# A change to a kernel

A Trainium2 kernel in Tile. Each change is traced through the code before it is run; then its result is given, and at the end why.

## The inputs

From the reference program:

~~~python
D_MODEL = 1024
BATCH = 1
SEQ = 512
DEPTH = 1
MLA_HEADS = 8
MLA_Q_LORA = 256
MLA_KV_LORA = 128
MLA_NOPE = 64
MLA_ROPE = 32
MLA_V = 64
MLA_QK = MLA_NOPE + MLA_ROPE
MLA_WIDTH = MLA_HEADS * MLA_V
ROPE_THETA = 10000.0
FOX_HEADS = 8
FOX_HEAD_DIM = 64
FOX_WIDTH = FOX_HEADS * FOX_HEAD_DIM
Q_BLOCK = 128
IN_SPLIT_SIZES = (MLA_Q_LORA, MLA_KV_LORA, MLA_ROPE, FOX_WIDTH, FOX_WIDTH, FOX_WIDTH, FOX_HEADS, D_MODEL, D_MODEL)
IN_COLS = MLA_Q_LORA + MLA_KV_LORA + MLA_ROPE + 3 * FOX_WIDTH + FOX_HEADS + 2 * D_MODEL
N_EXPERTS = 64
N_GROUPS = 8
TOPK_GROUPS = 4
TOP_K = 6
D_EXPERT = 256
D_SHARED = 256
ROUTED_SCALE = 2.5
EXPERT_BLOCK = 128
N_MOD = 6
NORM_EPS = 1e-6
NEG_INF = -1e30
HEAD_DIM = 64
H_NSA = 4
H_DIL = 6
H_SB = 6
DIL_PAIRS = ((128, 1), (512, 4), (2048, 16))
N_DIL_GROUPS = len(DIL_PAIRS)
H_PER_DIL = H_DIL // N_DIL_GROUPS
CMP_LEN = 32
CMP_STRIDE = 16
CMP_HIDDEN = 128
SEL_BLOCK = 64
SEL_TOPK = 16
WIN_NSA = 512
D_FF = 4 * D_MODEL
RMS_EPS = 1e-6
def setup_inputs(seed=0):
    out = dict(first_inputs(seed))
    for name, value in second_inputs(seed + 1).items():
        if name != "x":
            out[name + "_2"] = value
    return out
def setup_inputs(seed=0):
    import zlib
    import numpy as np
    out = dict(_drawn_inputs(seed))
    spreads = {}
    factors = {'g_mix_norm': 3.141,
     'g_q_lat': 8.0,
     'g_kv_lat': 6.682,
     'norm_mix_2': 4.624,
     'norm_mlp_2': 3.387,
     'qk_gain_nsa_2': 8.0,
     'qk_gain_dil_2': 8.0,
     'cmp_pe_2': 2.871}
    for name, (base, spread) in spreads.items():
        noise = np.random.default_rng([zlib.crc32(name.encode()), seed]).standard_normal(out[name].shape)
        drawn = base * np.exp(spread * noise) if base else spread * noise
        out[name] = jnp.asarray(drawn.astype(out[name].dtype))
    for name, factor in factors.items():
        out[name] = (out[name] * factor).astype(out[name].dtype)
    return out
~~~

## The kernel

This version passes the check below. Parts that the changes do not touch are left out, as marked.

~~~python
import math
from contextlib import ExitStack
from itertools import chain, islice
import numpy as np
import concourse.bass as bass
import concourse.tile as tile
from concourse import mybir
from concourse.bass import ds
from concourse._compat import with_exitstack
F32 = mybir.dt.float32
F32R = mybir.dt.float32r
BF = mybir.dt.bfloat16
# ... lines 13 to 15 left out
OP = mybir.AluOpType
AX = mybir.AxisListType
T, D, NCH = 512, 1024, 4
KC = D // 128
NEG = -1e30
EPS = 1e-6
def const_table():
# ... lines 23 to 39 left out
    for g, (w, r) in enumerate(((128, 1), (512, 4), (2048, 16))):
# ... lines 41 to 46 left out
        self.hi, self.lo = hi, lo
class Kern:
    def __init__(self, ctx, tc, I, out):
        self.ctx, self.tc, self.nc, self.I, self.out = ctx, tc, tc.nc, I, out
# ... lines 51 to 53 left out
        self.ps = ctx.enter_context(tc.tile_pool(name="ps", bufs=1, space=bass.MemoryType.PSUM))
    RAW, HALF = 2048, 1024
    NHI, NLO = 3, 3
    def raw(self, n):
        return self.rp.tile([128, self.RAW], F32, name="raw", bufs=self.nraw)[:, :n]
    def hilo(self, n):
        hi = self.wp.tile([128, self.HALF], F32R, name="whi", bufs=self.NHI)[:, :n]
        lo = self.wp.tile([128, self.HALF], F32R, name="wlo", bufs=self.NLO)[:, :n]
        return hi, lo
    def acc(self, name="acc"):
        return self.ps.tile([128, 512], F32, name=name, tag="acc", bufs=4)
    def sps(self, name="s"):
        return self.ps.tile([128, 512], F32, name=name, tag="s", bufs=2)
    def tps(self, name="t"):
        return self.ps.tile([128, 512], F32, name=name, tag="t", bufs=2)
    def split(self, src, hi, lo):
        self.nc.scalar.activation(hi, src, AF.Copy)
        return self.nc.vector.tensor_tensor(lo, src, hi.bitcast(F32), op=OP.subtract)
# ... lines 72 to 74 left out
    def pe(self, d):
        if self.chain is not None:
            if self.chain:
                self.order(self.chain[-1], d)
            self.chain = [d]
        return d
    def load_w(self, w, c0, n, k0=0, nk=KC):
        r = self.raw(nk * n).rearrange("p (k n) -> p k n", n=n)
        self.nc.sync.dma_start(r, w.rearrange("(k p) n -> p k n", p=128)[:, k0:k0 + nk, c0:c0 + n])
        return r
    def split_w(self, r, after=None):
        _, nk, n = r.shape
        hi, lo = self.hilo(nk * n)
        hi = hi.rearrange("p (k n) -> p k n", n=n)
        lo = lo.rearrange("p (k n) -> p k n", n=n)
        d = self.split(r, hi, lo)
        if after is not None:
            self.order(after, d)
        return Split(hi, lo)
    def mm3(self, out, lh, ll, rh, rl, start, stop):
        mm = self.nc.tensor.matmul
        mm(out, lh, rh, start=start, stop=False)
        mm(out, lh, rl, start=False, stop=False)
        mm(out, ll, rh, start=False, stop=stop)
    def stream(self, w, c0, n, nk=KC, k0=0):
        r = self.load_w(w, c0, n, k0, nk)
        h = min(nk, self.HALF // n)
        parts = [self.split_w(r[:, j:j + h]) for j in range(0, nk, h)]
        class B:
            def hi(_, k, s):
                return parts[k // h].hi[:, k % h, s]
            def lo(_, k, s):
                return parts[k // h].lo[:, k % h, s]
        return B()
    def proj(self, out, wb, s, act, nk=KC, ts=slice(None)):
        for k in range(nk):
            self.mm3(out[:, ts], wb.hi(k, s), wb.lo(k, s), act.hi[:, k, ts], act.lo[:, k, ts],
                     start=(k == 0), stop=(k == nk - 1))
    def proj_parts(self, out, wb, s, act):
        for k in range(KC):
            self.mm3(out, wb.hi(k, s), wb.lo(k, s), act.hi[:, k, :], act.lo[:, k, :], start=(k == 0), stop=(k == KC - 1))
# ... lines 116 to 119 left out
    def consts(self, between=()):
        between = iter(between)
        nc, keep, I = self.nc, self.keep, self.I
        self.cst = keep.tile([128, 8], F32, name="cst")
        nc.sync.dma_start(self.cst, I["cst"][:, :8])
        with self.tc.tile_pool(name="cs", bufs=1) as tp:
# ... lines 126 to 133 left out
            self.before = keep.tile([128, 128], BF, name="before")
# ... lines 135 to 144 left out
        at = 0
# ... lines 146 to 151 left out
        for _ in between:
# ... lines 153 to 161 left out
    def mod_load(self, half, k2):
        r = self.raw(2048).rearrange("p (k g n) -> p k g n", k=2, g=2)
# ... lines 164 to 168 left out
    def mod_first(self, pool, half, p):
        nc, I = self.nc, self.I
        if half == 0:
            self.condb = pool.tile([128, KC, 32], F32, name="condb")
            self.nc.scalar.activation(self.condb, self.cond[:, :, None].to_broadcast([128, KC, 32]), AF.Copy)
        for g in range(2):
            nc.tensor.matmul(p[32 * g:32 * g + 32], self.ones[0:1, 0:32], self.brow[:, 2 * g + half, :], start=True, stop=False)
        for k2 in range(4):
            r = self.modr.pop(0) if self.modr else list(self.mod_load(half, k2))[0]
            for u in range(2):
                k = 2 * k2 + u
                for g in range(2):
                    self.mod_last = nc.tensor.matmul(p[32 * g:32 * g + 32], self.condb[:, k, :], r[:, u, g, :],
                                                     start=False, stop=(k == KC - 1))
# ... lines 183 to 192 left out
        nc, I = self.nc, self.I
# ... lines 194 to 211 left out
    def rsqrt(self, y, ms, t):
# ... lines 213 to 215 left out
        for _ in range(3):
# ... lines 217 to 219 left out
    def rstd(self, srcs, st, scr, width=D, after=None):
        nc, n = self.nc, len(srcs)
        for j, src in enumerate(srcs):
# ... lines 223 to 229 left out
    def softmax_p(self, wk, s_ps, n):
# ... lines 231 to 233 left out
        P = wk.tile([128, 512], F32, name="P", tag="P", bufs=4)
# ... lines 235 to 246 left out
    def run(g):
        for _ in g:
            pass
    @staticmethod
    def mix(g, *fs):
        f = chain(*fs)
        for _ in g:
            next(f, None)
        Kern.run(f)
    def causal_pair(self, wk, qs, ks, vs, o):
        nc = self.nc
        PTs = []
        for hs in range(2):
            PT = wk.tile([128, 4, 512], F32, name="PT", tag="PT", bufs=2)
            PTs.append(PT)
            for i in range(NCH):
                n = (i + 1) * 128
                s = self.sps()
                nc.tensor.matmul(s[:, :n], qs[hs][:, i * 128:n], ks[hs][:, :n], start=True, stop=False)
# ... lines 266 to 292 left out
            kk = pool.tile([128, 512], F32, name="kk", tag="w2k", bufs=4)
# ... lines 294 to 308 left out
    def phase_a(self, ffn):
        nc, tc, I = self.nc, self.tc, self.I
# ... lines 311 to 313 left out
        hp = right.enter_context(tc.tile_pool(name="ah", bufs=1, side="right"))
        hT = Split(hp.tile([128, KC, T], F32R, name="hh", tag="hh"), hp.tile([128, KC, T], F32R, name="hl", tag="hl"))
# ... lines 316 to 324 left out
        def early():
            for k2 in range(2):
                for g, r in enumerate(self.mod_load(0, k2)):
# ... lines 328 to 350 left out
        def lat_w(j):
            if j not in lws:
                lws[j] = self.split_w(lraw[j // 2][:, 2 * (j % 2):2 * (j % 2) + 2])
# ... lines 354 to 360 left out
        def h_cols(half, p):
# ... lines 362 to 366 left out
            for j in range(4):
# ... lines 368 to 377 left out
                self.split(f, hT.hi[:, k, :], hT.lo[:, k, :])
# ... lines 379 to 382 left out
        def latents(half):
            for kk in range(4 * half, 4 * half + 4):
                wb, k = lat_w(kk // 2), kk % 2
                for c in range(NCH):
                    cc = slice(c * 128, (c + 1) * 128)
                    self.mm3(ps[c][:, :NL], hT.hi[:, kk, cc], hT.lo[:, kk, cc], wb.hi[:, k], wb.lo[:, k],
                             kk == 0, kk == KC - 1)
# ... lines 390 to 396 left out
        ps = [self.acc() for _ in range(NCH)]
# ... lines 398 to 403 left out
        def fox_qk(g, parts=(0, 1), bank=self.acc):
            for tl, base, row in [((fqt, 416, 64), (fkt, 928, 65))[j] for j in parts]:
                wb = self.stream(w, base + g * 256, 256)
                for j in range(2):
# ... lines 408 to 411 left out
                    yield from self.proj_parts(p, wb, slice(j * 128, (j + 1) * 128), hT)
# ... lines 413 to 417 left out
        lts = [unit("lat") for _ in range(2)]
        class Lat:
            def __getitem__(_, i):
# ... lines 421 to 423 left out
        for c in range(NCH):
            nc.scalar.activation(lat[:, c, 0:256], ps[c][:, 0:256], AF.Square, accum_out=ls[:, c:c + 1])
            nc.scalar.activation(lat[:, c, 256:384], ps[c][:, 256:384], AF.Square, accum_out=ls[:, 4 + c:5 + c])
# ... lines 427 to 432 left out
        for c in range(NCH):
            nc.vector.tensor_scalar(lat[:, c, 0:256], ps[c][:, 0:256], ls[:, 16 + c:17 + c], None, op0=OP.mult)
            nc.scalar.activation(lat[:, c, 256:384], ps[c][:, 256:384], AF.Copy, scale=ls[:, 20 + c:21 + c])
            nc.scalar.activation(lat[:, c, 384:416], ps[c][:, 384:416], AF.Copy)
            nc.vector.tensor_tensor(lf[:, c, :], ps[c][:, 416:424], bf, op=OP.add)
        for j, (o, jo, gn, gj) in enumerate(((qlat, 0, "g_q_lat", 0), (qlat, 1, "g_q_lat", 1), (kvlat, 0, "g_kv_lat", 0))):
# ... lines 439 to 497 left out
        hi, lo = self.hilo(1024)
# ... lines 499 to 505 left out
        for pr in range(4):
            g = pr // 2
            if pr % 2 == 0:
                px = self.sps("px")
                for k in range(2):
                    s = slice(768 + g * 128, 768 + (g + 1) * 128)
                    self.mm3(px, wqs[k].hi[:, s], wqs[k].lo[:, s], qlat.hi[:, k, :], qlat.lo[:, k, :], k == 0, k == 1)
# ... lines 513 to 515 left out
            for u in range(2):
# ... lines 517 to 519 left out
                for k in range(2):
                    s = slice(h * 96, (h + 1) * 96)
                    self.mm3(p[:96], wqs[k].hi[:, s], wqs[k].lo[:, s], qlat.hi[:, k, :], qlat.lo[:, k, :],
# ... lines 523 to 530 left out
            self.mm3(p, khv.hi[:, s], khv.lo[:, s], kvlat.hi[:, 0, :], kvlat.lo[:, 0, :], True, True)
# ... lines 532 to 538 left out
            if pr % 2:
                v_t.append(unit("vm").rearrange("p a (b n) -> p (a b) n", n=256))
                for c in range(NCH):
                    p = self.acc()
                    cc = slice(c * 128, (c + 1) * 128)
                    s = slice(512 + g * 256, 512 + (g + 1) * 256)
                    self.mm3(p[:, :256], kvlat.hi[:, 0, cc], kvlat.lo[:, 0, cc], khv.hi[:, s], khv.lo[:, s], True, True)
                    nc.scalar.activation(v_t[g][:, c, :], p[:, :256], AF.Copy)
        om = Split(ap.tile([128, 4, T], F32R, name="omh", tag="o0"), ap.tile([128, 4, T], F32R, name="oml", tag="o1"))
        of = Split(ap.tile([128, 4, T], F32R, name="ofh", tag="o2"), ap.tile([128, 4, T], F32R, name="ofl", tag="o3"))
# ... lines 549 to 554 left out
        def fox_v(g):
            wb = self.stream(w, 1440 + g * 256, 256)
            fv = unit("fv").rearrange("p a (b n) -> p (a b) n", n=256)
            fvt.append(fv)
            for c in range(NCH):
                p = self.acc()
                cc = slice(c * 128, (c + 1) * 128)
                for k in range(KC):
                    self.mm3(p[:, :256], hT.hi[:, k, cc], hT.lo[:, k, cc], wb.hi(k, ar), wb.lo(k, ar),
                             k == 0, k == KC - 1)
# ... lines 565 to 570 left out
        def gates(b):
            t = unit("gt")
            gt.append(t)
            wb = self.stream(w, 1960 + b * 256, 256)
            for j in range(2):
                p = self.acc()
                yield from self.proj_parts(p, wb, slice(j * 128, (j + 1) * 128), hT)
# ... lines 578 to 586 left out
        def mod_some(n):
            for _ in range(n):
# ... lines 589 to 599 left out
        mg = Split(hp.tile([128, KC, T], F32R, name="mgh", tag="hh"), hp.tile([128, KC, T], F32R, name="mgl", tag="hl"))
# ... lines 601 to 621 left out
        xr = self.xres
        with tc.tile_pool(name="wo", bufs=1, side="right") as wo:
            mgate = wo.tile([128, D], F32, name="mgate")
            for half in range(2):
                ps = [self.acc() for _ in range(4)]
                for kk in range(KC):
                    if kk % 2 == 0:
                        r = self.load_w(I["w_out"][0], 0, D, kk, 2)
                    if half == 0 and kk == 4:
                        self.rowcast(mgate, self.modd[0:1, :])
                        for i in range(NCH):
                            nc.sync.dma_start(xr[:, i, :], I["x"][0, i * 128:(i + 1) * 128, :])
# ... lines 634 to 639 left out
                    wb = self.split_w(r[:, kk % 2:kk % 2 + 1])
                    for c in range(2):
                        cc = slice((2 * half + c) * 128, (2 * half + c + 1) * 128)
                        for n in range(2):
                            s = slice(n * 512, (n + 1) * 512)
                            self.mm3(ps[2 * c + n], mg.hi[:, kk, cc], mg.lo[:, kk, cc], wb.hi[:, 0, s], wb.lo[:, 0, s],
                                     kk == 0, kk == KC - 1)
                for c in range(2):
                    for n in range(2):
                        s = slice(n * 512, (n + 1) * 512)
                        f = wo.tile([128, 512], F32, name="of", bufs=2)
                        nc.vector.tensor_tensor(f, ps[2 * c + n], mgate[:, s], op=OP.mult)
                        x = xr[:, 2 * half + c, s]
# ... lines 653 to 673 left out
    E = 64
# ... lines 675 to 686 left out
    def parts(self, p):
        a, out = 0, []
        for j, n in enumerate(self.kind(p)[0]):
# ... lines 690 to 692 left out
    def experts(self, p):
        share, ranks, _ = self.kind(p)
        return [j for j in range(len(share)) if ranks is None or ranks[j] is not None]
    def open_head(self):
# ... lines 697 to 700 left out
        hp = self.hp = self.hd.enter_context(self.tc.tile_pool(name="bh", bufs=1))
# ... lines 702 to 705 left out
        self.wro = hp.tile([128, KC, self.E], F32, name="wro")
        self.wsg = hp.tile([128, KC, 256], F32, name="wsg")
        self.wsu = hp.tile([128, KC, 256], F32, name="wsu")
        self.h2T = hp.tile([128, KC, T], F32, name="h2T")
# ... lines 710 to 713 left out
    def ffn_norm(self, half):
        nc, hp, hT = self.nc, self.hp, self.h2T
        xr = [self.xres[:, 2 * half + c, :] for c in range(2)]
# ... lines 717 to 719 left out
        rs = self.rstd(xr, st, lambda j: scr)
        for c in range(2):
            i = 2 * half + c
            h2 = np_.tile([128, D], F32, name="h2", bufs=2)
            nc.vector.scalar_tensor_tensor(h2, xr[c], rs[c], self.af, op0=OP.mult, op1=OP.mult)
            nc.vector.tensor_tensor(h2, h2, self.shf, op=OP.add)
            nc.sync.dma_start(self.h2d[i * 128:(i + 1) * 128, :], h2)
            for h in range(2):
# ... lines 728 to 733 left out
                if h:
                    nc.vector.tensor_copy(hT[sl], t4)
                else:
                    nc.scalar.activation(hT[sl], t4, AF.Copy)
# ... lines 738 to 757 left out
    def route(self, h):
        nc, hp, hT, E = self.nc, self.hp, self.h2T, self.E
        cs = slice(2 * h, 2 * h + 2)
        sco, M, cho, gs = (t[:, cs] for t in (self.sco, self.M, self.cho, self.gs))
        pl = self.sps("lg")
        for c in range(2):
            for k in range(KC):
                self.routed = nc.tensor.matmul(pl[:, c * E:(c + 1) * E], hT[:, k, (2 * h + c) * 128:(2 * h + c + 1) * 128], self.wro[:, k],
                                 start=(k == 0), stop=(k == KC - 1))
# ... lines 767 to 789 left out
        nc.vector.tensor_copy(self.Mb[:, cs], M)
# ... lines 791 to 796 left out
    def gu(self, h):
# ... lines 798 to 801 left out
        if t < self.NP + self.NX:
            return self.raw(2048)
        return self.spare()
    def last(self):
        return self.rp.tile([128, self.RAW], F32, name="raws")
# ... lines 807 to 812 left out
    def spare(self):
        return self.ep.tile([128, self.RAW], F32, name="rawl", bufs=self.NY)
    def load_gu(self, r, sel, e, h):
        r = r.rearrange("p (u k n) -> p u k n", u=2, k=4)
        for u, name in enumerate(("w_exp_gate", "w_exp_up")):
# ... lines 818 to 850 left out
    def slots_T(self, xg):
        nc, ep = self.nc, self.ep
        xT = ep.tile([128, KC, 128], F32, name="xT", bufs=2)
# ... lines 854 to 863 left out
    def expert_h(self, parts, xT, gate, name="hs"):
        nc, ep = self.nc, self.ep
        pg = self.acc()
        for kk in range(KC):
            for a, b, ws in parts:
                self.pe(nc.tensor.matmul(pg[a:b].rearrange("p (u n) -> p u n", u=2), xT[:, kk, a:b], ws[kk // 4][:, kk % 4], start=(kk == 0), stop=(kk == KC - 1)))
# ... lines 870 to 873 left out
    def hidden_T(self, hs):
# ... lines 875 to 878 left out
        hT = ep.tile([128, 2, 128], F32, name="hT")
        nc.scalar.activation(hT, t[:, :256].rearrange("p (j n) -> p j n", j=2), AF.Copy)
        return hT
    def expert_out(self, parts, hT, y=None):
        nc, ep = self.nc, self.ep
        y = y or Split(ep.tile([128, D], F32R, name="yh"), ep.tile([128, D], F32R, name="yl"))
        for h in range(2):
            p = self.acc()
            s = slice(h * 512, (h + 1) * 512)
            for j in range(2):
                for a, b, ws in parts:
                    self.pe(nc.tensor.matmul(p[a:b], hT[:, j, a:b], ws[2 + j][:, s], start=(j == 0), stop=(j == 1)))
# ... lines 891 to 898 left out
    def combine(self, done, cs=range(NCH)):
        nc, xr = self.nc, self.xres
        for c in cs:
            for h in range(2):
                p = self.acc()
                s = slice(h * 512, (h + 1) * 512)
                for i, (S, y) in enumerate(done):
                    l = S[:, c * 128:(c + 1) * 128]
                    self.pe(nc.tensor.matmul(p, l, y.hi[:, s], start=(i == 0), stop=False))
                    self.pe(nc.tensor.matmul(p, l, y.lo[:, s], start=False, stop=(i == len(done) - 1)))
                nc.vector.tensor_tensor(xr[:, c, s], xr[:, c, s], p, op=OP.add)
    def phase_b(self):
        nc, tc, I = self.nc, self.tc, self.I
        xr, hT, hp = self.xres, self.h2T, self.hp
        E, STAT, NB, NS, NF = self.E, self.STAT, self.NB, self.NS, self.NF
        bwx = ExitStack()
        self.rp, self.nraw = bwx.enter_context(tc.tile_pool(name="bw", bufs=1, side="right")), self.NX
        rt = bwx.enter_context(tc.tile_pool(name="rt", bufs=1, side="right"))
        wd = self.last().rearrange("p (k n) -> p k n", k=2)
        nc.sync.dma_start(wd, I["w_sh_down"][0].rearrange("(k p) n -> p k n", p=128))
        def load_fixed(p):
            es = self.FIXED[p]
            loads[p] = {j: [None] * 4 for j in range(len(es))}
            for h in range(2):
                for j, e in enumerate(es):
# ... lines 924 to 929 left out
        def shared(h):
            ts = slice(256 * h, 256 * h + 256)
            for t, name in ((self.wsg, "g"), (self.wsu, "u")):
                p = self.acc()
                for j in range(2):
                    for k in range(KC):
                        d = nc.tensor.matmul(p[:, j * 256:(j + 1) * 256], t[:, k, j * 128:(j + 1) * 128], hT[:, k, ts],
                                             start=(k == 0), stop=(k == KC - 1))
# ... lines 938 to 940 left out
                if name == "g":
                    nc.scalar.activation(hsT[:, :, ts], p, AF.Silu)
                else:
                    nc.vector.tensor_tensor(hsT[:, :, ts], hsT[:, :, ts], p, op=OP.mult)
        loads = {}
        load_fixed(0)
        hsT = rt.tile([128, 2, T], F32, name="hsT")
# ... lines 948 to 965 left out
        for n, _, ranks in self.KINDS:
            for j, a in enumerate(ranks or ()):
# ... lines 968 to 973 left out
        for c in range(NCH):
            o_ = pp[:, c * E:(c + 1) * E]
            for cc in range(c):
                nc.tensor.matmul(o_, self.onesb, Mb[:, cc, :], start=(cc == 0), stop=False)
# ... lines 978 to 1003 left out
        for j, src in enumerate((key, cnr)):
# ... lines 1005 to 1008 left out
        P = hp.tile([64, NS, NB], F32, name="P")
        nc.vector.tensor_scalar(P, self.ranks, cc_[:, 2:3], None, op0=OP.is_equal)
        for p, es in enumerate(self.FIXED):
            for i, e in enumerate(es):
# ... lines 1013 to 1028 left out
        for p, es in enumerate(self.FIXED):
# ... lines 1030 to 1035 left out
        for n, share, _ in self.KINDS:
            for i, a in enumerate(share):
# ... lines 1038 to 1053 left out
        slot, pgate = perm
# ... lines 1055 to 1078 left out
        nc.gpsimd.tensor_tensor(wd, wd, self.gff[:, None, :].to_broadcast([128, 2, D]), op=OP.mult)
        load_fixed(1)
        self.hd.close()
        ex = ExitStack()
        self.ep = ep = ex.enter_context(tc.tile_pool(name="be", bufs=1))
# ... lines 1084 to 1089 left out
        def tiles(p):
            ws, parts = loads.pop(p), self.parts(p)
            n = min(b - a for a, b, _ in parts)
            return [(o, o + n, ws.get(j, ws[0])) for a, b, j in parts for o in range(a, b, n)]
        ks = [list(range(p, p + n)) for p, n in zip(np.cumsum([0] + [k[0] for k in self.KINDS]).tolist(), [k[0] for k in self.KINDS])]
        seq = ks[0][:]
        for i, p in enumerate(ks[2] + ks[3] + ks[5]):
            seq.append(p)
            if i % 2 == 0 and 2 <= i <= 10:
                seq += [ks[1].pop(0), ks[4].pop(0)]
        assert sorted(seq) == list(range(NB))
        due, todo = {}, seq[STAT:]
        n = 2
        while todo:
            p = todo[0]
            q = next(e for e in np.cumsum([k[0] for k in self.KINDS]).tolist() if p < e)
            bs = list(range(p, min(p + n, q)))
            todo = [t for t in todo if t not in bs]
            due.setdefault(seq.index(p) - (7 if seq.index(p) > 9 else 4), []).append(bs)
            n = 3
        stream, ngu, ndn = [], self.NP + self.NX + self.NY, self.NHI + self.NLO + self.ND
        ug, ud = [], []
        for i, p in enumerate(seq):
            es = self.experts(p)
            for h in range(2):
                for j in es:
                    t = len(ug)
                    free = -1 if t < ngu else 2 * ug[t - ngu]
                    ug.append(i)
                    if i >= STAT:
                        stream.append((max(free, 2 * i - 4), free, 2 * i, len(stream), p, j, h))
            for j in es:
                for k in range(2):
                    t = len(ud)
                    free = -1 if t < ndn else 2 * ud[t - ndn] + 1
                    ud.append(i)
                    if i >= STAT:
                        stream.append((max(free, 2 * i - 3), free, 2 * i + 1, len(stream), p, j, 2 + k))
        last = {0: -1, 1: -1}
        for n, (at, *r) in enumerate(stream):
            last[r[-1] > 1] = at = max(at, last[r[-1] > 1])
            stream[n] = (at, *r)
        stream.sort()
        ids_of = {}
        def issue(now):
            while stream and stream[0][1] <= now:
                p, j, h = stream.pop(0)[-3:]
                if (p, j) not in ids_of:
                    ld, (e,) = nc.values_load_multi_w_load_instructions(
                        ids[0:1, j * NB + p:j * NB + p + 1], engines=[mybir.EngineType.SP], min_val=0, max_val=E - 1)
                    if len(ends) > 2:
                        self.order(ends[-3], ld[0])
                    ids_of[p, j] = e
                e, w = ids_of[p, j], loads.setdefault(p, {}).setdefault(j, [None] * 4)
                if h < 2:
                    w[h] = self.load_gu(self.gu(h), dyn, e, h)
# ... lines 1146 to 1152 stand in the diff
        for d in sorted(k for k in due if k < 0):
            for bs in due.pop(d):
# ... lines 1155 to 1160 stand in the diff
            more = nc.values_load(late[0:1, n2:], min_val=0, max_val=n2)
            with tc.If(more > 0):
                with tc.For_i(0, more) as q:
                    j = nc.values_load(late[0:1, ds(q, 1)], min_val=0, max_val=n2 - 1)
                    c4 = ep.tile([128, NCH], F32, name="c4")
                    p4 = ep.tile([128, NCH, 6], BF, name="p4")
                    lj = ep.tile([128, 1], F32, name="lj")
                    nc.vector.tensor_copy(lj, lim2[:, ds(j, 1)])
                    nc.vector.tensor_copy(c4, slot[:, :, ds(j, 1)].rearrange("p c o -> p (c o)"))
                    nc.vector.tensor_scalar(c4, c4, lj, None, op0=OP.subtract)
                    nc.vector.tensor_copy(p4, pay[:, :, ds(j, 1), :].rearrange("p c o f -> p (c o) f"))
                    ne = nc.values_load(cnt[0:1, ds(j, 1)], min_val=-T, max_val=T)
                    e = nc.values_load(ids[0:1, ds(j, 1)], min_val=0, max_val=E - 1)
                    for b in range(NCH):
                        with tc.If(ne > 128 * b):
                            if b:
                                nc.vector.tensor_scalar(c4, c4, -128.0, None, op0=OP.add)
                            o1 = ep.tile([128, 1], I32, name="o_tok")
                            o2 = ep.tile([128, 1], F32, name="o_tokf")
                            o3 = ep.tile([128, 1], F32, name="o_gate")
                            self.run(self.slot_info(ep, 1, [(0, 128, c4[:, :, None], lambda c, j: p4[:, c, :])], (o1, o2, o3)))
                            xg = xo[:, :D]
                            nc.gpsimd.memset(xg, 0.0)
                            self.gather(xg, o1)
                            xT = self.slots_T(xg)
                            w = [self.load_gu(go[h], dyn, e, h) for h in range(2)]
                            w += [self.load_down(od[:, k * D:(k + 1) * D], dyn, e, k) for k in range(2)]
                            parts = [(0, 128, w)]
                            hs = self.expert_h(parts, xT, o3, "ho")
                            self.combine([(self.pick(o2), self.expert_out(parts, self.hidden_T(hs)))])
        def up(xT, p):
            parts = tiles(p)
            return parts, self.expert_h(parts, xT, gate[:, p:p + 1])
        nxt = None
        self.chain = []
        for i, p in enumerate(seq):
            infos = [info(bs) for bs in due.get(i, [])]
            for g in infos[:1]:
                next(g)
            if nxt is None:
                nxt = up(xT, p)
            (parts, hs), nxt = nxt, None
            if i == NB - 2:
                self.combine(done)
                done = []
                self.chain = None
                overflow()
                self.chain = []
            issue(2 * i)
            if i + 3 < NB:
                q = seq[i + 3]
                self.gather(xgs[i % 3], tok[:, q:q + 1])
            if i + 1 < NB:
                xT = self.slots_T(xgs[(i + 1) % 3])
                if i + 1 >= NB - 1:
                    nxt = up(xT, seq[i + 1])
            y = None
            if i == NB - 1:
                y = self.hold.tile([128, self.RAW], F32, name="rawh", bufs=self.NP).bitcast(F32R)
                y = Split(y[:, :D], y[:, D:])
            if done and i < NB - 1:
                self.combine(done, range(0, 2))
            hT = self.hidden_T(hs)
            if done and i < NB - 1:
# ... lines 1225 to 1240 stand in the diff
        self.gains = g[:, :D], g[:, D:]
        self.rowcast(self.gains[0], I["g_final"].rearrange("(o d) -> o d", o=1))
# ... lines 1243 to 1249 stand in the diff
        gfin, gmix = self.gains
# ... lines 1251 to 1257 stand in the diff
                sq = sq2[:, (a + j) % 2 * D:][:, :D]
                d = nc.scalar.activation(sq, xs[j], AF.Square, accum_out=st[:, 0, j:j + 1])
                self.order(self.pin, d)
                nc.vector.scalar_tensor_tensor(sq, sq, 1.0, self.gff, op0=OP.mult, op1=OP.mult, accum_out=st[:, 1, j:j + 1])
            nc.vector.tensor_scalar(st[:, 0], st[:, 0], 1.0 / D, EPS, op0=OP.mult, op1=OP.add)
            nc.vector.reciprocal(st[:, 2], st[:, 0])
            nc.vector.scalar_tensor_tensor(st[:, 1], st[:, 1], 1.0 / D, st[:, 2], op0=OP.mult, op1=OP.mult)
            nc.vector.tensor_scalar(st[:, 1], st[:, 1], EPS, None, op0=OP.add)
            self.rsqrt(st[:, 4:6], st[:, 0:2], st[:, 2:4])
            nc.vector.tensor_tensor(st[:, 0], st[:, 4], st[:, 5], op=OP.mult)
            for j in range(G):
                i = a + j
                xn = xn2[:, i % 2 * D:][:, :D]
                self.fence = nc.vector.scalar_tensor_tensor(xn, xs[j], st[:, 0, j:j + 1], gmix, op0=OP.mult, op1=OP.mult)
                for h in range(2):
                    t = self.tps()
                    for k in range(4):
                        kk = 4 * h + k
                        nc.tensor.transpose(t[:, k * 128:(k + 1) * 128], xn[:, kk * 128:(kk + 1) * 128], self.ident)
                    sl = (slice(None), slice(4 * h, 4 * h + 4), slice(i * 128, (i + 1) * 128))
                    self.split(t.rearrange("p (k n) -> p k n", k=4), hT.hi[sl], hT.lo[sl])
            if a == 0:
                self.fence0 = self.fence
        for i in range(NCH):
            d = nc.vector.scalar_tensor_tensor(xr[:, i], xr[:, i], self.nst[:, 20 + i % 2 - 12 * (i < 2):][:, :1], gfin, op0=OP.mult, op1=OP.mult)
            self.order(self.fence, d)
        self.ex.close()
        self.early.close()
    def norm_chunk(self, pool, i, gname, hT, after=None):
        nc = self.nc
        g0 = self.col0[gname]
        x = self.xres[:, i, :]
        xn = pool.tile([128, D], F32, name="xn", tag="xn", bufs=2)
        st = pool.tile([128, 3], F32, name="nst", bufs=2)
        rs = self.rstd([x], st, lambda j: xn, after=after)[0]
        nc.vector.tensor_scalar(xn, x, rs, None, op0=OP.mult)
        for h in range(2):
            t = self.tps()
            for k in range(4):
                kk = 4 * h + k
                nc.tensor.transpose(t[:, k * 128:(k + 1) * 128], xn[:, kk * 128:(kk + 1) * 128], self.ident)
            f = pool.tile([128, 4, 128], F32, name="nf", tag="nf", bufs=2)
            nc.vector.tensor_tensor(f, t.rearrange("p (k n) -> p k n", k=4),
                                    self.cols[:, g0 + 4 * h:g0 + 4 * h + 4, None].to_broadcast([128, 4, 128]),
                                    op=OP.mult)
            sl = (slice(None), slice(4 * h, 4 * h + 4), slice(i * 128, (i + 1) * 128))
            self.split(f, hT.hi[sl], hT.lo[sl])
    def qk_norm(self, pool, p, gcol, dst):
        nc = self.nc
        n = p.shape[-1]
        sq = pool.tile([128, 512], F32, name="qsq", tag="w2k", bufs=3)[:, :n]
        nc.scalar.activation(sq, p, AF.Square)
        tot = self.tps()
        nc.tensor.matmul(tot[:, :n], self.bd, sq, start=True, stop=True)
# ... lines 1312 to 1324 left out
    def open_c(self):
# ... lines 1326 to 1328 left out
        self.chp = self.crx.enter_context(tc.tile_pool(name="chp", bufs=1, side="right"))
        hp = self.chp
        self.cT = Split(hp.tile([128, KC, T], F32R, name="c_hh", tag="hh"), hp.tile([128, KC, T], F32R, name="c_hl", tag="hl"))
        self.pin = nc.scalar.preload_act_table_set("natural_log_exp_and_others")
        self.order(self.act_last, self.pin)
    def phase_c(self):
        nc, tc, I = self.nc, self.tc, self.I
        ar = slice(0, None)
        xr, hp, hT = self.xres, self.chp, self.cT
# ... lines 1338 to 1343 left out
        def w2k(name, dt=F32):
            return ap.tile([128, 512], dt, name=name, tag="w2k", bufs=3)
        def unit(name):
            return ap.tile([128, 2, 512], F32, name=name, tag="u4", bufs=6)
        bd = self.bd = ap.tile([128, 128], F32, name="bd")
        nc.vector.memset(bd, 0.0)
        nc.vector.memset(bd[0:64, 0:64], 1.0)
        nc.vector.memset(bd[64:128, 64:128], 1.0)
        g = ap.tile([128, 6], F32, name="gains")
        for u in range(2):
            nc.sync.dma_start(g[u * 64:(u + 1) * 64, 0:4], I["qk_gain_nsa_2"][0].rearrange("n d -> d n"))
            nc.sync.dma_start(g[u * 64:(u + 1) * 64, 4:6], I["qk_gain_dil_2"][0].rearrange("n d -> d n"))
        gq = ap.tile([128, 2], F32, name="gq")
        nc.vector.tensor_scalar(gq[:, 0:1], g[:, 0:1], 0.125, None, op0=OP.mult)
        nc.vector.tensor_scalar(gq[:, 1:2], g[:, 4:5], 0.125, None, op0=OP.mult)
        gk = ap.tile([128, 1], F32, name="gk")
        nc.vector.tensor_copy(gk[0:64], g[0:64, 2:3])
        nc.vector.tensor_copy(gk[64:128], g[64:128, 3:4])
        mk = []
        for j in range(3):
            f = w2k("mkf")
            nc.sync.dma_start(f, cst[:, 13 + j, :])
            m = ap.tile([128, 512], BF, name=f"mk{j}")
            nc.vector.tensor_copy(m, f)
            mk.append(m)
        cm = ap.tile([128, 4, 31], F32, name="cm")
        nc.sync.dma_start(cm, I["cst"][:, 8 + 22 * 512:].rearrange("p (c n) -> p c n", c=4))
        cmb = ap.tile([128, 124], BF, name="cmb")
        nc.vector.tensor_scalar(cmb, cm.rearrange("p c n -> p (c n)"), -1.0, -NEG, op0=OP.add, op1=OP.mult)
        smask = ap.tile([128, 128], BF, name="smask")
        nc.vector.tensor_scalar(smask, self.before, -1.0, -NEG, op0=OP.add, op1=OP.mult)
        ntri = ap.tile([128, 128], F32R, name="ntri")
        nc.vector.tensor_scalar(ntri, self.before, -1.0, None, op0=OP.add)
        nones = ap.tile([128, 128], F32R, name="nones")
        nc.vector.tensor_scalar(nones, self.ones, -1.0, None, op0=OP.mult)
        def aug(t, rows):
            nc.sync.dma_start(t[64:66], rows)
        def nsa_q():
            qa = []
            wb = self.stream(w, 0, 256)
            for j in range(2):
                t = unit("qa")
                aug(t, cst[0:2, 6 + 2 * j:8 + 2 * j, :])
                p = self.acc()
                self.proj(p, wb, slice(j * 128, (j + 1) * 128), hT)
                self.qk_norm(ap, p, [gq[:, 0:1]] * 2, [t[0:64, u, :] for u in range(2)])
                qa.append(t)
            return qa
        def nsa_kv():
            N = 396
            kvt = ap.tile([128, 4, 128], F32, name="kvt")
            kvc, ksw = [ap.tile([128, 512], F32, name=n, tag="PTd", bufs=3).rearrange("p (c n) -> p c n", c=4)
                        for n in ("kvc", "ksw")]
# ... lines 1397 to 1410 stand in the diff
                nc.vector.tensor_copy(ksw[:, c].rearrange("p (s d) -> p s d", s=2), p4[:, 0])
                nc.scalar.activation(kvt[:, c, 0:128].rearrange("p (s d) -> p s d", s=2), p4[:, 1], AF.Copy)
                nc.vector.tensor_scalar(gt[:, c, :], ps[c][:, 384:396], -80.0, None, op0=OP.max)
            nc.scalar.activation(gt, gt, AF.Exp, scale=-1.0)
            nc.vector.tensor_scalar(gt, gt, 1.0, None, op0=OP.add)
            nc.vector.reciprocal(gt, gt)
            ks = unit("ks")
            for j in range(2):
                nc.sync.dma_start(ks[64:66, j, :], cst[0:2, 10, :])
            t = self.tps()
            for c in range(NCH):
                nc.tensor.transpose(t[:, c * 128:(c + 1) * 128], ksw[:, c], self.ident)
            self.qk_norm(ap, t, [gk, gk], [ks[0:64, u, :] for u in range(2)])
            return kvc, kvt, gt, ks
        def nsa_cmp(kvc):
            w1 = []
            for c in range(2):
                t = ap.tile([128, 16, 128], F32, name="w1", tag="PT", bufs=2)
                nc.sync.dma_start(t, I["cmp_w1_2"][0, c].rearrange("(a p) h -> p a h", p=128))
                w1.append(t)
            misc = ap.tile([128, 512], F32, name="misc", tag="P", bufs=4)
            w2 = misc[:, 0:128].rearrange("p (c d) -> p c d", c=2)
            nc.sync.dma_start(w2, I["cmp_w2_2"][0].rearrange("c h d -> h c d"))
            per = misc[0:32, 128:256]
            nc.sync.dma_start(per, I["cmp_pe_2"][0].rearrange("c (a l) d -> (c a) (l d)", l=2))
            t = self.tps()
            nc.tensor.transpose(t[:, :32], per, self.ident[:32, :32])
            pe = misc[:, 256:288].rearrange("p (c a) -> p c a", c=2)
            nc.vector.tensor_copy(pe, t[:, :32].rearrange("p (c a) -> p c a", c=2))
            t = self.tps()
            for c in range(NCH):
                nc.tensor.transpose(t[:, c * 128:(c + 1) * 128], kvc[:, c], self.ident)
            raws = [ap.tile([128, 512], F32, name="craw", tag="P", bufs=4).rearrange("p (a n) -> p a n", a=16)
                    for _ in range(2)]
            for c in range(2):
                raw = raws[c]
                nc.gpsimd.memset(raw[:, :, 31:], 0.0)
                for l in range(2):
                    rows = slice(l * 64, (l + 1) * 64)
                    for half in range(2):
                        a0 = 8 * half
                        src = t[c * 64:(c + 1) * 64, 16 * half:16 * half + 496].rearrange("p (n a l) -> p a n l", a=8, l=2)
                        nc.vector.tensor_tensor(raw[rows, a0:a0 + 8, :31], src[:, :, :, l],
                                                pe[rows, c, a0:a0 + 8, None].to_broadcast([64, 8, 31]), op=OP.add)
            yield
            ph = self.acc()
            for a in range(16):
                for c in range(2):
                    nc.tensor.matmul(ph[c * 32:(c + 1) * 32, :128], raws[c][:, a, :], w1[c][:, a, :], start=(a == 0), stop=(a == 15))
            yield
            hn, tg = misc[0:64, 288:416], ap.tile([64, 512], F32, name="tg", tag="P", bufs=4)[:, :128]
            nc.vector.tensor_copy(hn, ph[:64, :128])
            nc.scalar.activation(tg, ph[:64, :128], AF.Square)
            nc.vector.tensor_scalar(tg, tg, 0.044715, 1.0, op0=OP.mult, op1=OP.add)
# ... lines 1465 to 1489 left out
        def block_proj(c0, b, fin):
            wb = self.stream(w, c0 + 256 * b, 256)
            for j in range(2):
                p = self.acc()
                yield from self.proj_parts(p, wb, slice(j * 128, (j + 1) * 128), hT)
# ... lines 1495 to 1515 left out
        def v_proj(c0, name):
            vt = ap.tile([128, 4, 384], F32, name=name)
            ps = [self.acc() for _ in range(NCH)]
            for h in range(2):
                wb = self.stream(w, c0, 384, nk=4, k0=4 * h)
                for k in range(4):
                    kk = 4 * h + k
                    for c in range(NCH):
                        cc = slice(c * 128, (c + 1) * 128)
                        self.mm3(ps[c][:, :384], hT.hi[:, kk, cc], hT.lo[:, kk, cc], wb.hi(k, ar), wb.lo(k, ar),
                                 kk == 0, kk == KC - 1)
            for c in range(NCH):
                nc.scalar.activation(vt[:, c, :], ps[c][:, :384], AF.Copy)
            return vt
        def nsa_pair(pr, qt, ks, kvt, gt, kc, vc):
            po = self.acc("po")
            qs = [qt[:66, u, :] for u in range(2)]
            s = self.sps()
            for u in range(2):
                for i in range(NCH):
                    o = (4 * u + i) * 31
                    nc.tensor.matmul(s[:, o:o + 31], qs[u][:, i * 128:(i + 1) * 128], kc[:66, :31],
# ... lines 1538 to 1541 left out
            P = ap.tile([128, 512], F32, name="Pc", tag="P", bufs=4)
# ... lines 1543 to 1564 left out
            for src in range(2):
                PTs = []
                for u in range(2):
                    PT = ap.tile([128, 4, 512], F32, name="PT", tag="PT", bufs=2)
                    for i in range(NCH):
                        n = (i + 1) * 128
                        s = self.sps()
                        nc.tensor.matmul(s[:, :n], qs[u][:, i * 128:n], ks[:66, src, :n], start=True, stop=False)
# ... lines 1573 to 1584 left out
        def dil_all(vt):
            po = self.acc("po")
            for i in range(NCH):
# ... lines 1588 to 1590 left out
                for u in range(2):
                    st = hold[:, 3, 16 * u:16 * u + 16]
                    sts.append(st)
                    for gr in range(3):
# ... lines 1595 to 1601 left out
                        P = hold[:, gr, :] if u else ap.tile([128, 512], F32, name="P", tag="P", bufs=4)
# ... lines 1603 to 1613 left out
                for gr in range(3):
                    PTs = []
                    for u, st in enumerate(sts):
# ... lines 1617 to 1633 left out
        def sb_scores(pr):
# ... lines 1635 to 1641 left out
            for kb, start in blocks:
                for u, at in enumerate(ats):
# ... lines 1644 to 1648 left out
            for kb, _ in blocks:
# ... lines 1650 to 1669 left out
        def sb_sums(u, at, sp):
            mm = nc.tensor.matmul
            a = {}
            for kb, n in ((2, 256), (1, 512), (0, 512)):
# ... lines 1674 to 1680 left out
                for j, x in enumerate((sp[kb].hi, sp[kb].lo)):
# ... lines 1682 to 1707 left out
        for _ in range(7): next(q)
        next(cmp_)
        next(cmp_)
        for _ in range(10 - 7): next(q)
        kc, vc = next(cmp_)
        for _ in range(2): next(q)
# ... lines 1714 to 1719 left out
        for _ in range(4): next(q, None)
# ... lines 1721 to 1730 left out
        def out_half(pool, name, act, nkk, half, fin, k0=0):
            ps = [self.acc() for _ in range(4)]
            for kk in range(nkk):
                if kk % 2 == 0:
                    r = self.load_w(I[name][0], 0, D, k0 + kk, 2)
                wb = self.split_w(r[:, kk % 2:kk % 2 + 1])
                for c in range(2):
                    cc = slice((2 * half + c) * 128, (2 * half + c + 1) * 128)
                    for n in range(2):
                        s = slice(n * 512, (n + 1) * 512)
                        self.mm3(ps[2 * c + n], act.hi[:, kk, cc], act.lo[:, kk, cc], wb.hi[:, 0, s], wb.lo[:, 0, s],
                                 kk == 0, kk == nkk - 1)
            for c in range(2):
                i = 2 * half + c
                for n in range(2):
                    s = slice(n * 512, (n + 1) * 512)
                    nc.vector.tensor_tensor(xr[:, i, s], xr[:, i, s], ps[2 * c + n], op=OP.add)
                fin(i)
        mT = Split(hp.tile([128, KC, T], F32R, name="m_hh", tag="hh"), hp.tile([128, KC, T], F32R, name="m_hl", tag="hl"))
# ... lines 1750 to 1759 left out
        ps0 = [self.acc() for _ in range(2)]
# ... lines 1761 to 1770 left out
        for half in range(2):
            u = Split(up.tile([128, 16, T], F32R, name="uh", bufs=1), up.tile([128, 16, T], F32R, name="ul", bufs=1))
            for b in range(8):
                if half == 0 and b == 0:
                    up_first(slice(256, 512))
                else:
                    wb = self.stream(I["w_up_2"][0], half * 2048 + b * 256, 256)
                for j in range(2):
                    if half == 0 and b == 0:
                        p = ps0[j]
                    else:
                        p = self.acc()
                        self.proj(p, wb, slice(j * 128, (j + 1) * 128), mT)
# ... lines 1784 to 1787 left out
            for n in range(2):
                s = slice(n * 512, (n + 1) * 512)
                ps = [self.acc() for _ in range(NCH)]
                for q in range(4):
                    wb = self.stream(I["w_down_2"][0], n * 512, 512, nk=4, k0=half * 16 + q * 4)
                    for k in range(4):
                        kk = q * 4 + k
                        for c in range(NCH):
                            cc = slice(c * 128, (c + 1) * 128)
                            self.mm3(ps[c], u.hi[:, kk, cc], u.lo[:, kk, cc], wb.hi(k, ar), wb.lo(k, ar),
                                     kk == 0, kk == 15)
                for c in range(NCH):
                    nc.vector.tensor_tensor(xr[:, c, s], xr[:, c, s], ps[c], op=OP.add)
                    if half:
                        nc.sync.dma_start(self.out[0, c * 128:(c + 1) * 128, s], xr[:, c, s])
# ... lines 1803 to 1808 left out
def block_kernel(ctx, tc, I, out, phases="A"):
# ... lines 1810 to 1812 left out
    else:
# ... lines 1814 to 1816 left out
        if "B" in phases:
            with tc.tile_pool(name="xx", bufs=1, side="right") as xp:
# ... lines 1819 to 1846 left out
def kernel(**inputs):
# ... lines 1848 to 1851 left out
    arrays, I = {}, {}
    for name in _INS + ['cst']:
        a = _np.ascontiguousarray(inputs[name]) if name != 'cst' else const_table()
        arrays[f"in_{name}_dram"] = a
        I[name] = nc.dram_tensor(f"in_{name}_dram", a.shape, mybir.dt.from_np(a.dtype), kind="ExternalInput").ap()
# ... lines 1857 to 1861 left out
~~~

## The check

Each version is built for the chip and then run in the instruction-level simulator with its race detector on. The run must end, and the outputs must be finite and agree with the reference within bounds. A version can fail by a data race, a semaphore race, a deadlock, NaN or inf, wrong values, a read of memory that it has not written, or a refusal by the build. The simulator fills memory that was never written with NaN and refuses most reads of bytes that still belong to an earlier tile. Tile gives a tile its slot at its first write; tiles of one tag take their slots in the order in which the code first writes them, while other ready work may be reordered; a deadlock over slots is found when the kernel is built. The race detector takes semaphore waits and drains, with what follows from them, as order. Queue order serves between TensorE's matmuls and transposes, except in the row-tile case below; on another engine it does not order a compute instruction's write after an earlier compute instruction's read, whatever the distance. It also counts as data races, when nothing orders them, two engines on one PSUM bank and 32-partition quadrant, reads included; two matmuls from different row tiles of one tiling mode into one bank and quadrant; and two Pool instructions in which different Q7 cores both read or both write the same 16 partitions, the cores being counted from each operand's start partition. A wait on an engine's compute instruction covers its earlier compute instructions. Most reads of SBUF or PSUM bytes last written under another tensor's name are refused, padding included.

## Change 1, to the kernel above

~~~diff
--- before.py
+++ after.py
@@ -1146,7 +1146,7 @@
                 else:
                     w[h] = self.load_down(self.down(h - 2), dyn, e, h - 2)
                     ends.append(self.last_load)
-        down_at = {i: [c] for c, i in enumerate([i for i, p in enumerate(seq) if len(self.experts(p)) == 3][:NCH])}
+        down_at = {i: [c] for c, i in enumerate([i for i, p in enumerate(seq) if len(self.experts(p)) == 3][1:3])}
         ends, done = [], []
         fixed_down(1, 1)
         issue(-1)
@@ -1155,6 +1155,13 @@
                 self.run(info(bs))
         self.gather(xgs[2], tok[:, seq[2]:seq[2] + 1])
         xT = self.slots_T(xgs[0])
+        def shared_out(c):
+            for n in range(2):
+                pd = self.acc()
+                s = slice(n * 512, (n + 1) * 512)
+                for k in range(2):
+                    self.pe(nc.tensor.matmul(pd, hsT[:, k, c * 128:(c + 1) * 128], wd[:, k, s], start=(k == 0), stop=(k == 1)))
+                nc.vector.tensor_tensor(xr[:, c, s], xr[:, c, s], pd, op=OP.add)
         def overflow():
             xo = self.hold.tile([128, self.RAW], F32, name="rawh", bufs=self.NP)
             go, od = [self.spare() for _ in range(2)], self.last()
@@ -1225,16 +1232,15 @@
                 self.combine(done, range(2, NCH))
                 done = []
             for c in down_at.get(i, []):
-                for n in range(2):
-                    pd = self.acc()
-                    s = slice(n * 512, (n + 1) * 512)
-                    for k in range(2):
-                        self.pe(nc.tensor.matmul(pd, hsT[:, k, c * 128:(c + 1) * 128], wd[:, k, s], start=(k == 0), stop=(k == 1)))
-                    nc.vector.tensor_tensor(xr[:, c, s], xr[:, c, s], pd, op=OP.add)
+                shared_out(c)
             done.append((self.pick(tokf[:, p:p + 1]), self.expert_out(parts, hT, y)))
             for g in infos:
                 self.run(g)
             issue(2 * i + 1)
+        self.combine(done, range(0, 2))
+        for c in range(2, NCH):
+            shared_out(c)
+        self.combine(done, range(2, NCH))
         self.chain = None
         assert not stream
         g = self.hold.tile([128, self.RAW], F32, name="rawh", bufs=self.NP)
@@ -1243,7 +1249,7 @@
         self.rowcast(self.gains[1], I["norm_mix_2"])
         nc.gpsimd.tensor_tensor(self.gains[1], self.gains[0], self.gains[1], op=OP.mult)
         nc.gpsimd.tensor_tensor(self.gff, self.gains[0], self.gains[0], op=OP.mult)
-        self.done, self.ex = done, ex
+        self.ex = ex
         bwx.close()
     def tail(self):
         nc, xr, hT = self.nc, self.xres, self.cT
@@ -1251,7 +1257,6 @@
         G = 2
         sq2, xn2 = [self.hold.tile([128, self.RAW], F32, name="rawh", bufs=self.NP) for _ in range(2)]
         for a in range(0, NCH, G):
-            self.combine(self.done, range(a, a + G))
             st = self.nst[:, a * 6:(a + G) * 6].rearrange("p (s n) -> p s n", s=6)
             xs = [xr[:, a + j, :] for j in range(G)]
             for j in range(G):
@@ -1397,14 +1402,17 @@
             gt = ap.tile([128, 4, 12], F32, name="gt")
             raws = [self.load_w(w, 256, N, 4 * h, 4) for h in range(2)]
             ps = [self.acc() for _ in range(NCH)]
-            for q in range(4):
-                wb = self.split_w(raws[q // 2][:, 2 * (q % 2):2 * (q % 2) + 2], self.fence0 if q >= 0 else None)
-                for k in range(2):
-                    kk = 2 * q + k
-                    for c in range(NCH):
-                        cc = slice(c * 128, (c + 1) * 128)
-                        self.mm3(ps[c][:, :N], hT.hi[:, kk, cc], hT.lo[:, kk, cc], wb.hi[:, k], wb.lo[:, k],
-                                 kk == 0, kk == KC - 1)
+            wbs = {}
+            for cs, qs in ((range(0, 2), range(0, 3)), (range(2, NCH), range(0, 3)), (range(NCH), range(3, 4))):
+                for q in qs:
+                    if q not in wbs:
+                        wbs[q] = self.split_w(raws[q // 2][:, 2 * (q % 2):2 * (q % 2) + 2], self.fence0)
+                    for k in range(2):
+                        kk = 2 * q + k
+                        for c in cs:
+                            cc = slice(c * 128, (c + 1) * 128)
+                            self.mm3(ps[c][:, :N], hT.hi[:, kk, cc], hT.lo[:, kk, cc], wbs[q].hi[:, k], wbs[q].lo[:, k],
+                                     kk == 0, kk == KC - 1)
             for c in range(NCH):
                 nc.scalar.activation(kvc[:, c], ps[c][:, 0:128], AF.Copy)
                 p4 = ps[c][:, 128:384].rearrange("p (s v d) -> p v s d", s=2, v=2)
~~~

### Trace

**Step 1. The diff in order.**
- `down_at`: two block positions instead of up to four, carrying c = 0 and 1.
- `shared_out(c)`: the old inline body as a function. It reads `hsT` and `wd`, writes two `acc` banks, and adds into `xr[:, c]`.
- Loop body: calls `shared_out(c)`.
- After the loop: `combine(done, 0..1)`, `shared_out(2)`, `shared_out(3)`, `combine(done, 2..3)`, all before `self.chain = None`.
- End of `phase_b`: `self.done` is gone. `tail`: its `combine` is gone.
- `nsa_kv`: the projection runs as (c 0,1; q 0..2), (c 2,3; q 0..2), (all c; q 3), keeping split weights in `wbs`. It touches tags `whi`, `wlo` and four `acc` banks.

**Step 2. `down_at`.** The inner list holds the positions i whose block has three experts, in `seq` order. `[1:3]` takes the second and third, enumerated as c = 0 and 1. Together with `range(2, NCH)` after the loop, c = 0, 1, 2, 3 are each added once. This needs at least three such blocks. The passing code needed four to cover all chunks, so the count holds. The sums into `xr` are complete.

**Step 3. Which entries does the final `combine` hold?** At i = NB-2, `combine(done)` runs, `done = []`, and that block's pair is appended later in the trip. At i = NB-1 the guards `if done and i < NB - 1` are false, so a second pair is appended. `done` then has two pairs, and the new calls cover chunks 0..1 and 2..3 once each. The removed calls in `tail` covered the same ranges, so nothing is counted twice. `tail` no longer reads `self.done` in the printed lines. The `y` tiles live in `ep` and in `hold`, and `ex` is not closed until the end of `tail`, so they are live.

**Step 4. The `rawh` tag.** `y` at NB-1 takes a `rawh` slot. Then come `g`, `sq2` and `xn2`. Formerly `y` was still read by `combine` for a = 2, after `sq2` and `xn2` were written. Now its last read comes before `g` is written. The demand for slots falls. This closes.

**Step 5. `nsa_kv` slots and sums.** Each `split_w` takes 2·396 = 792 columns of a 1024-column `whi` and `wlo` tile. `NHI, NLO = 3, 3`. q = 0, 1, 2 take three slots of each tag. The second group finds them in `wbs` and creates none. q = 3 needs the slot of q = 0, whose last reader is in group two, earlier in the code, so that wait can be met. For bank c, kk runs 0..5 and then 6..7. `start` comes at kk == 0 and `stop` at kk == 7, once per bank. Each `acc` tile is its own bank, so one group's `first_mm` cannot clear another's bits; the Trainium skill's page on PSUM limits the clearing to the bank holding the output. This closes. `self.fence0` is set at a == 0 of `tail`, and the passing code passed it for every q too (`q >= 0` is always true).

**Step 6. Are `hsT` and `wd` still alive after the loop?** `hsT` is in `rt` and `wd` in `rp`, both under `bwx`. `bwx.close()` stands after the new calls, so the pools are open. There remains the slot inside the pool: `wd = self.last()...`, where `last` is `self.rp.tile([128, self.RAW], F32, name="raws")`. The pool was opened as `tc.tile_pool(name="bw", bufs=1, side="right")`, and the call passes no `bufs`. So the tag `raws` has one slot.

**Step 7. Who else takes `raws`?** `overflow()` has `go, od = [self.spare() for _ in range(2)], self.last()`. `od` is a second tile on that one slot. It is first written by `self.load_down(od[:, k * D:(k + 1) * D], dyn, e, k)` inside the `tc.If`. `overflow()` is called at i == NB-2. For `od` to get the slot, `wd` must be released, which depends on all of its accessors.

Before the change, the readers of `wd` sat in the loop at the first four three-expert positions. That was compatible with `od` at NB-2. Now the readers for c = 2 and 3, `wd[:, k, s]` in `shared_out`, stand after the loop, two trips past `overflow()`. So `od`'s first write waits for matmuls that come later in the code. No printed line of `phase_b` sets `self.rp` again; lines 1084 to 1089 are left out.

**Step 8. Could those later matmuls be moved ahead of the overflow block?** `chain` is reset to `[]` after `overflow()`, so the chain alone does not tie them to it. But each `shared_out` first writes a `self.acc()` tile, and `acc` has four slots given in code order. Overflow's own `acc` tiles come first: `pg` in `expert_h`, `p` in `expert_out`, `p` in `combine`. The `p` of `expert_out` is written by matmuls reading `ws[2 + j]`, which are the halves of `od`. The `pd` for c = 2 cannot be first written before those tiles are.

So `pd` waits on overflow's `acc` tiles, these wait on the load into `od`, that waits on `wd`'s release, and the release waits on the matmul into `pd`. The cycle closes, and moving ready work does not open it.

**Step 9. Does the runtime condition spare it?** `tc.If(more > 0)` only decides execution. The slot for `od` has to be assigned when the kernel is scheduled, whatever `more` is. The cycle therefore appears while building, before any simulated access.

**Step 10. Remaining place: PE order of the moved calls.** The new matmuls use `self.pe` with the chain on, each ordered behind the previous one in code order. That adds forward edges only. The additions into `xr` are VectorE instructions on tracked tiles. No race is seen there.

**Step 11. Weighing.** The projection reorder, the moved `combine` and the split of chunks all hold. The one fault is the longer life of `wd` across `overflow()`, whose `od` needs the same single `raws` slot. It is independent of schedule and met at build time. The forecast is a deadlock over slots.

Verdict before the run: it deadlocks (chance of passing: 4 in 100).

### Result

The version deadlocked.

~~~text
DeadlockException: Deadlock detected!
Tile raws_8873 (needed by I-8888, BassTileConditionalBlock from kernel.py::1169) is waiting for a slot of tag 'raws' (without tag= or offset=, a tile's tag is its name) of pool 'bw' (bufs=1); all of that tag's slots are held by raws_3712.
If the tiles on a line above must be live at the same time, raise bufs= for their tag or give some of them another tag.
  line 1866, in kernel: with tile.TileContext(nc) as tc:
~~~

## Trying a fix

Steps 6 to 8 found this fault. raws_3712 is `wd`, holder of the one slot of tag 'raws' in pool 'bw' (bufs=1); raws_8873 is `od`, needed by I-8888, the conditional block of kernel.py::1169. The repair lets overflow reuse `go[0]` after `expert_h`, so the moved `shared_out` calls stay and no slot is added.

~~~diff
--- before.py
+++ after.py
@@ -1165,5 +1165,5 @@
         def overflow():
             xo = self.hold.tile([128, self.RAW], F32, name="rawh", bufs=self.NP)
-            go, od = [self.spare() for _ in range(2)], self.last()
+            go = [self.spare() for _ in range(2)]
             more = nc.values_load(late[0:1, n2:], min_val=0, max_val=n2)
             with tc.If(more > 0):
@@ -1192,7 +1192,7 @@
                             xT = self.slots_T(xg)
                             w = [self.load_gu(go[h], dyn, e, h) for h in range(2)]
-                            w += [self.load_down(od[:, k * D:(k + 1) * D], dyn, e, k) for k in range(2)]
                             parts = [(0, 128, w)]
                             hs = self.expert_h(parts, xT, o3, "ho")
+                            w += [self.load_down(go[0][:, k * D:(k + 1) * D], dyn, e, k) for k in range(2)]
                             self.combine([(self.pick(o2), self.expert_out(parts, self.hidden_T(hs)))])
         def up(xT, p):
~~~

With `od` gone, no printed tile after `wd` asks for 'raws', so `wd` can live to `bwx.close()`. `go[0]` has 2048 columns, exactly two halves of D. Its gate and up weights are last read in `expert_h`; Tile makes the new loads wait for those matmuls, and `parts` sees the extended list `w`. The remaining risk is a left-out use of `ws` or `raws`, or a second fault hidden in the moved sums. Chance of passing: 85 in 100.

The patched version passed the check.

The run confirms that the build gets past the slot conflict and that the moved `shared_out` calls pass the check; it was not run on a chip. The patch cures the fault for the check and keeps the whole change. It gives up an overlap: in overflow, the down-weight loads now wait for the matmuls of `expert_h` that read `go[0]`. The result does not show whether `more > 0` held. No other printed place needs mending.

## Why change 1 failed

A slot passes to a later tile of its tag only after every use of the earlier tile, so no such use may depend on the later tile's work. Before the change, `[:NCH]` put all matmuls that read `wd` at the first three-expert positions, ahead of `overflow()`, so one slot served both tiles.

On a chip. The build stops while the instructions are being ordered, so no program exists and nothing reaches a chip.

The trace in hindsight. The real cause was reached. Step 7 decided it, and step 8 showed that the scheduler could not move the later readers ahead; both hold.

Left-out lines carried, among others, three points: the count of three-expert blocks in step 2, and in step 7 the place of the first four of them ahead of `overflow()` and whether `self.rp` is set again. The result settles the last, since it names pool `bw`. The patched version keeps the moved `combine`, the split chunks and the reordered projection, and it passes, which agrees with how steps 2 to 5 closed them.

To carry over. When uses of a tile move to a later place, list every other tile of its tag and check whether one is first written between the old and the new place, inside a conditional block too. With one slot, the moved use must not depend on that later tile's work.
